# A change to a kernel

A Trainium2 kernel in raw Bass. Each change is traced through the code before it is run; then its result is given, and at the end why.

## The inputs

From the reference program:

~~~python
D_MODEL = 1024
BATCH = 1
SEQ = 256
DEPTH = 1
MIX = D_MODEL // 2
GM_CHUNK = 128
GM_GROUPS = 4
GM_GW = MIX // GM_GROUPS
CONV_WIDTH = 4
LRU_BLOCKS = 8
LRU_BW = MIX // LRU_BLOCKS
LRU_C = 8.0
N_HEADS = 8
HEAD_DIM = MIX // N_HEADS
N_KV = 2
HPG = N_HEADS // N_KV
CMP_LEN = 32
CMP_STRIDE = 16
SLC_LEN = 64
SLC_TOPN = 8
WIN = 512
Q_BLOCK = 128
NSA_Q = N_HEADS * HEAD_DIM
NSA_KV = N_KV * HEAD_DIM
POOL_WINDOWS = (2, 4, 8, 16)
POOL_GROUPS = len(POOL_WINDOWS)
POOL_GW = MIX // POOL_GROUPS
N_BRANCH = 4
N_GROUPS = 4
EXPERTS_PER_GROUP = 4
N_EXPERTS = N_GROUPS * EXPERTS_PER_GROUP
EXPERT_TOPK = 2
D_EXPERT = D_MODEL // 2
EPS = 1e-6
NEG_INF = -1e30
FORCE_SCORE = 1e6
IN_SPLITS = (MIX, MIX, MIX, MIX, NSA_Q, 6 * NSA_KV, 3 * N_HEADS, MIX, N_BRANCH * D_MODEL)
N_IN = sum(IN_SPLITS)
_gather_bg = jax.vmap(jax.vmap(_gather_blocks))
DEPTH_2 = 2
CHUNK = 64
HEAD_DIM_2 = 64
NORM_EPS = 1e-6
D_RWKV = D_MODEL // 2
N_RWKV_HEADS = D_RWKV // HEAD_DIM_2
D_CONV = D_MODEL // 2
def setup_inputs(seed=0):
    out = dict(first_inputs(seed))
    for name, value in second_inputs(seed + 1).items():
        if name != "x":
            out[name + "_2"] = value
    return out
def setup_inputs(seed=0):
    import zlib
    import numpy as np
    out = dict(_drawn_inputs(seed))
    spreads = {}
    factors = {'gm_norm_g': 8.0,
     'gm_b': 2.703,
     'lru_ba': 8.0,
     'lru_bx': 8.0,
     'cmp_pe': 8.0,
     'pool_scale': 2.914,
     'router_b_expert': 4.842,
     'a_lnx_g_2': 4.844,
     'a_lnx_b_2': 3.607,
     'b_ln_g_2': 3.477,
     'b_ln_b_2': 3.665,
     'c_q_norm_g_2': 7.591,
     'c_k_norm_g_2': 8.0,
     'router_b_group': 8.0}
    for name, (base, spread) in spreads.items():
        noise = np.random.default_rng([zlib.crc32(name.encode()), seed]).standard_normal(out[name].shape)
        drawn = base * np.exp(spread * noise) if base else spread * noise
        out[name] = jnp.asarray(drawn.astype(out[name].dtype))
    for name, factor in factors.items():
        out[name] = (out[name] * factor).astype(out[name].dtype)
    return out
~~~

## The kernel

This version passes the check below. Parts that the changes do not touch are left out, as marked.

~~~python
import numpy as np
import concourse.bass as bass
from concourse import mybir
from contextlib import ExitStack
FP32 = mybir.dt.float32
BF16 = mybir.dt.bfloat16
F32R = mybir.dt.float32r
ACT = mybir.ActivationFunctionType
ALU = mybir.AluOpType
AX = mybir.AxisListType
P = 128
D = 1024
T = 256
KD = D // P
# ... lines 15 to 17 left out
UNIT = 2048
# ... lines 19 to 21 left out
RING = 6
# ... lines 23 to 25 left out
N_HEADS, N_TYPES = 8, 3
N_CMP = 15
N_FOX = 16
# ... lines 29 to 108 left out
def pack(parts, given):
    out = np.zeros((P, sum(w for _, w in parts)), np.float32)
    table, _ = offsets(parts)
# ... lines 112 to 122 left out
def lay_out(a):
# ... lines 124 to 160 left out
    two = lambda v: np.concatenate([v, v]).reshape(P, 1)
# ... lines 162 to 173 left out
def build(nc, x_t, stream, small_1, cmp_w1, small_2, consts, out):
    n_units = stream.shape[0]
    assert n_units % RING == 0
    with ExitStack() as ctx:
# ... lines 178 to 180 left out
        def S(name):
            if name not in sems:
                sems[name] = ctx.enter_context(nc.semaphore("s_" + name))
            return sems[name]
        ring = sb("ring", [P, RING, UNIT])
# ... lines 186 to 188 left out
        X = sb("X", [P, KD, T])
        H = sb("H", [P, KD, T])
        SQ = sb("SQ", [P, KD, T])
        rstd = sb("rstd", [P, T])
# ... lines 193 to 203 left out
        bank = [ctx.enter_context(nc.psum_tensor(f"bank{n}", [P, 512], FP32)) for n in range(8)]
        def C(name, *dims):
            a, w = OFF_C[name]
            return con[:, a:a + w]
# ... lines 208 to 213 left out
        def tiles(ap, n):
            return ap.rearrange("p (m t) -> p m t", m=n)
# ... lines 216 to 223 left out
        cut = Carve(arena, ARENA)
# ... lines 225 to 228 left out
        mg = tiles(cut(4 * KD * T), 4 * KD)
        after_mg = cut.at
# ... lines 231 to 237 stand in the diff
        cw1_flat = cut(2 * 32 * HD)
# ... lines 239 to 245 stand in the diff
        late = arena[:, after_mg - 16 * T:after_mg]
# ... lines 247 to 249 left out
        v_c = cut(2 * HD)
# ... lines 251 to 260 stand in the diff
        gsum, rt_w2 = route[:, 56:64], route[:, 286:288]
        cut = Carve(arena, ARENA)
        kkt, qt, kh, bh = (tiles(cut(MT * T), MT) for _ in range(4))
        bon, gup = (tiles(cut(MT * T), MT) for _ in range(2))
# ... lines 265 to 271 left out
        cut = Carve(arena, ARENA, phase)
# ... lines 273 to 283 left out
        cut = Carve(arena, ARENA)
        fq = tiles(cut(2 * KD * T), 2 * KD)
        f_sq, f_rs = (tiles(cut(2 * 2 * T), 2) for _ in range(2))
        f_v = tiles(cut(TT * D), TT)
# ... lines 288 to 294 stand in the diff
            return tiny[:, at:at + width]
# ... lines 296 to 303 left out
        GROUPS = (["u0", "u1", "v0", "v1", "ga0", "ga1", "re0", "re1", "q0", "q1", "kvc", "ks", "vs", "kw", "vw",
                   "g24", "xd0", "xd1"] + [f"mg{n}" for n in range(16)])
        GI = {name: n for n, name in enumerate(GROUPS)}
        PARTS = ["ks", "kw", "g24"]
        FULL, unit = {}, 0
# ... lines 309 to 322 left out
        N_SLOTS = N_HEADS * N_TYPES
# ... lines 324 to 330 left out
        for name in GI:
            if FULL[name][0] in ("ab", "c"):
                FULL[name] = ("unit_used", D_UNITS[FULL[name][0]] + FULL[name][1])
        STEP0, SPLIT0 = {"moe": 0}, {"moe": 0}
        for n in range(4):
            STEP0[f"ffn{n}"] = MOE_STEPS + n * FFN_STEPS
# ... lines 337 to 345 stand in the diff
        def split_order(name, steps, eng, split, use):
            def trip(used, first, static, i=None, half=None):
                split(first, static, i)
                use(used, static % 2, half)
# ... lines 350 to 359 left out
            use(steps - 1, (steps - 1) % 2)
# ... lines 361 to 370 stand in the diff
            sp.dma_start(X[:, :, :], x_t.rearrange("(k p) t -> p k t", p=P)).then_inc(S("x"), 16)
            def load(s, unit):
                sp.dma_start(ring[:, s, :], unit.rearrange("a p n -> (a p) n")).then_inc(S(f"unit{s}"), 16)
# ... lines 374 to 380 left out
            with sp.Fori(0, n_units // RING - 1) as i:
                for s in range(RING):
                    sp.wait_ge(S("unit_used"), i * RING + s + 1)
                    load(s, stream[bass.ds(i * RING + (RING + s), 1), :, :])
            sp.wait_ge(S("out"), 1)
            sp.dma_start(out.rearrange("(k p) t -> p k t", p=P), X[:, :, :]).then_inc(S("stored"), 16)
            sp.wait_ge(S("stored"), 16)
        @block.gpsimd
        def _(pool):
            chain = [0]
            def link(ins):
                chain[0] += 1
                ins.then_inc(S("pool_chain"), 1)
                pool.wait_ge(S("pool_chain"), chain[0])
# ... lines 395 to 399 left out
            pool.wait_ge(S("proj_free"), GI["xd1"] + 1)
            link(pool.tensor_tensor(win_a[:, :, 1:16 + T], xd[:, :, 1:16 + T], xd[:, :, 0:15 + T], ALU.add))
            src, dst = win_a, win_b
            for m, w in enumerate(WINDOWS):
                if m < MT - 1:
                    link(pool.tensor_tensor(dst[:, m + 1:, w:16 + T], src[:, m + 1:, w:16 + T],
                                            src[:, m + 1:, 0:16 + T - w], ALU.add))
                first = C("pool_n").rearrange("p (m t) -> p m t", m=4)[:, m, :]
                link(pool.tensor_tensor(first_cols[:, m, :], src[:, m, 16:32], first, ALU.mult))
                link(pool.tensor_scalar(src[:, m, 16:16 + T], src[:, m, 16:16 + T], 1.0 / w, None, ALU.mult))
                link(pool.tensor_copy(src[:, m, 16:32], first_cols[:, m, :]))
# ... lines 411 to 417 stand in the diff
                b = h % 2
# ... lines 419 to 421 left out
                m = C("mask3")
# ... lines 423 to 426 left out
        def _(act):
            chain = [0]
            def link(ins):
                chain[0] += 1
# ... lines 431 to 437 stand in the diff
                src = bank[5 + n % 2][:, 0:dst.free_size()]
                if len(dst.shape) == 3:
                    src = tiles(src, dst.shape[1])
                act.activation(dst, src, func, scale=scale).then_inc(S("proj_free"), 1)
            def root_mean(name, scale=1.0 / D, eps=0, width=T):
# ... lines 443 to 468 left out
            act.wait_ge(S("proj_free"), GI["v1"] + 1)
            for t in range(TT):
                link(act.activation(tiles(v_junk, 2)[:, t, :], v1[:, t, :], ACT.Square, accum_out=v_ss[:, t:t + 1]))
            act.wait_ge(S("con"), 16)
            act.activation(v_rstd, v_ss, ACT.Sqrt, bias=C("eps")[:, 0:1], scale=1.0 / MIX).then_inc(S("v_sums"), 1)
# ... lines 474 to 487 stand in the diff
                act.wait_ge(S("pt_full"), n + 1)
                if n >= 2:
# ... lines 490 to 496 stand in the diff
                if j == 1:
                    act.wait_ge(S("side_full"), SI["hid"] + 1)
                    act.activation(hid_c[:, :, 0:N_CMP], tiles(bank[7][:, 0:32], 2)[:, :, 0:N_CMP], gelu).then_inc(S("side_free"), 1)
                if j == 2:
                    act.wait_ge(S("lam_abs"), 1)
                    act.activation(lam_z, lam_t, ACT.Exp, scale=-1.0).then_inc(S("lam_z"), 1)
                    act.wait_ge(S("lam_u"), 1)
                    act.activation(lam_l, lam_t, ACT.Ln).then_inc(S("lam_l"), 1)
                if j in (7, 8, 9, 10):
                    name, dst, bias = (("wa0", th_r, hb_a), ("wa1", th_r, hb_a), ("wx0", th_i, hb_x),
                                       ("wx1", th_i, hb_x))[j - 7]
                    act.wait_ge(S("side_full"), SI[name] + 1)
                    for t in range(2):
                        m = 2 * (j % 2 == 0) + t
                        ins = act.activation(dst[:, m, :], bank[7][:, t * T:(t + 1) * T], ACT.Tanh,
                                             bias=bias[:, m:m + 1], scale=0.5)
                    ins.then_inc(S("side_free"), 1)
                if j in (11, 12):
                    name = f"po{j - 11}"
                    act.wait_ge(S("side_full"), SI[name] + 1)
                    for t in range(2):
                        m = 2 * (j - 11) + t
                        ins = act.activation(yd[:, m, :], bank[7][:, t * T:(t + 1) * T], ACT.Copy,
                                             scale=P1("pool_s")[:, m:m + 1])
                    ins.then_inc(S("side_free"), 1)
                if j == 13:
                    act.wait_ge(S("log_a"), 1)
                    act.activation(th_i[:, :, :], th_r[:, :, :], ACT.Tanh).then_inc(S("tanh_l"), 1)
                    act.activation(th_r[:, :, :], th_r[:, :, :], ACT.Exp).then_inc(S("decay"), 1)
                if j == 15:
                    act.wait_ge(S("e_ok"), 1)
                    act.activation(e_b[:, :, :], e_b[:, :, :], ACT.Sqrt).then_inc(S("e_root"), 1)
# ... lines 529 to 536 stand in the diff
                lap = 16 * (unit // RING + 1)
                act.wait_ge(S(f"unit{unit % RING}"), lap if i is None else i * 16 + lap)
                act.wait_ge(S("unit_used"), n + (D_UNITS[name] - SPLIT + 1))
                act.activation(w_hi[:, unit % SPLIT, :], ring[:, unit % RING, :], ACT.Copy).then_inc(S("w_hi"), 1)
# ... lines 541 to 543 left out
            def h_rounded(n):
                for k in range(KD):
                    act.wait_ge(S("normed"), n * KD + k + 1)
                    act.activation(h_hi[:, k, :], H[:, k, :], ACT.Copy).then_inc(S("h_hi"), 1)
# ... lines 548 to 554 left out
            act.activation(gsum, gsum, ACT.Exp).then_inc(S("rt_e"), 1)
            act.wait_ge(S("rt_2"), 1)
            act.activation(rt_w2, rt_w2, ACT.Exp).then_inc(S("rt_e"), 1)
            def silu_steps(name, steps):
                u0 = D_UNITS[name]
                def use(s, parity, half=None):
                    act.wait_ge(S("unit_used"), u0 + 2 if isinstance(s, int) and s == 0 else s * 3 + (u0 + 1))
                    act.activation(sil[parity], tiles(bank[4 + 2 * parity][:, :], 2), ACT.Silu)\
                       .then_inc(S("silu_done"), 1)
                split_order(name, steps, act, lambda n, static, i=None: split(name, n, static, i), use)
            silu_steps("moe", MOE_STEPS)
            act.wait_ge(S("out_1"), 1)
# ... lines 567 to 583 stand in the diff
                h_rounded(3 + (first - 3) // 2)
                silu_steps(f"ffn{n}", FFN_STEPS)
# ... lines 586 to 596 left out
            act.activation(pp[0:HD, 12, :], pp[0:HD, 12, :], ACT.Tanh).then_inc(S("lora_in"), 1)
            act.activation(pp[:, 13, :], pp[:, 13, :], ACT.Tanh, scale=0.5).then_inc(S("lora_in"), 1)
# ... lines 599 to 602 left out
            for m in range(MT):
                act.activation(lw[:, m, :], bank[m // 2][:, (m % 2) * T:(m % 2 + 1) * T], ACT.Tanh,
                               bias=hd_base[:, m:m + 1], scale=0.5).then_inc(S("lora_out"), 1)
            for m in range(MT):
                act.activation(rate[:, m, :], bank[2 + m // 2][:, (m % 2) * T:(m % 2 + 1) * T], ACT.Tanh,
                               bias=hi_base[:, m:m + 1], scale=0.5).then_inc(S("lora_out"), 1)
            for n in range(2, 6):
                evac(f"ab{n}", pr[:, 2 * n:2 * n + 2, 1:1 + T], ACT.Copy)
            for n in range(2):
                act.wait_ge(S("side_full"), SI[f"gu{n}"] + 1)
                act.activation(gup[:, 2 * n:2 * n + 2, :], tiles(bank[7][:, :], 2), ACT.Copy).then_inc(S("side_free"), 1)
# ... lines 614 to 618 left out
            act.activation(e_p[:, :, :], e_p[:, :, :], ACT.Exp).then_inc(S("exps"), 1)
            act.activation(e_n[:, :, :], cum_l[:, :, :], ACT.Exp, scale=-1.0).then_inc(S("exps"), 1)
            act.wait_ge(S("kk_used"), 1)
            act.activation(e_l[:, :, :], cum_l[:, :, :], ACT.Exp).then_inc(S("exps"), 1)
# ... lines 623 to 647 left out
            act.activation(ctmp[:, :, :], cacc[:, :, :], ACT.Square).then_inc(S("ln_sq"), 1)
            root_mean("ln2", scale=1.0 / MIX, eps=2)
            act.wait_ge(S("ln_scaled"), 1)
            for m in range(MT):
                act.activation(H[:, MT + m, :], cacc[:, m, :], ACT.Silu, bias=P2("ln_b")[:, m:m + 1],
                               scale=P2("ln_g")[:, m:m + 1]).then_inc(S("y_conv"), 1)
            act.wait_ge(S("unit_used"), D_UNITS["ab_out"] + 1)
# ... lines 655 to 665 left out
            for n in range(8):
                act.wait_ge(S(FULL[f"c{n}"][0]), FULL[f"c{n}"][1])
                if n >= 2:
                    act.wait_ge(S("side_full"), SI[f"hs{n - 2}"] + 1)
                act.activation(f_sq[:, n % 2, :], bank[5 + GI[f"c{n}"] % 2][:, :], ACT.Square).then_inc(S("f_sq"), 1)
# ... lines 671 to 677 left out
            act.activation(fe[0:N_FOX, :], fa[0:N_FOX, :], ACT.Exp, scale=-1.0).then_inc(S("f_exp"), 1)
            act.wait_ge(S("f_one"), 1)
            act.activation(fl[0:N_FOX, :], fa[0:N_FOX, :], ACT.Ln).then_inc(S("f_log"), 1)
            for n in range(8):
                act.wait_ge(S("side_full"), SI[f"cb{n}"] + 1)
                act.activation(f_cum[:, 2 * n:2 * n + 2, :], tiles(bank[7][:, :], 2), ACT.Copy).then_inc(S("side_free"), 1)
            def fox_slot(n):
# ... lines 685 to 703 stand in the diff
            ffn(3, 13)
        @block.vector
        def _(dve):
            chain = [0]
            def link(ins):
                chain[0] += 1
                ins.then_inc(S("dve_chain"), 1)
                dve.wait_ge(S("dve_chain"), chain[0])
            def h_left(nth):
                for half in range(2):
                    ks = slice(4 * half, 4 * half + 4)
                    dve.wait_ge(S("h_hi"), nth * KD + 4 * half + 4)
# ... lines 716 to 725 left out
            def norm(n, side, gain, dst):
                dve.wait_ge(S("side_free"), SI[side] + 1)
                link(dve.reciprocal(rstd[:, :], rstd[:, :]))
                for k in range(KD):
                    dve.scalar_tensor_tensor(dst[:, k, :], X[:, k, :], gain[:, k:k + 1], rstd[:, :], ALU.mult,
                                             ALU.mult).then_inc(S("normed"), 1)
# ... lines 732 to 796 left out
            def soft_2(n):
                b, h, kind = n % 2, n // 3, n % 3
                dve.wait_ge(S("exp_done"), 2 * (n + 1))
                inv = inv_sum[:, 2 * b:2 * b + 2]
                link(dve.reciprocal(inv, row_sum[:, 2 * b:2 * b + 2]))
                link(dve.tensor_tensor(inv, inv, gates3[:, :, 3 * h + kind], ALU.mult))
                for t in range(TT):
                    i = inv[:, t:t + 1]
                    if kind == 0:
                        w = p_cmp[:, t * P:t * P + N_CMP]
# ... lines 807 to 813 stand in the diff
                link(dve.tensor_scalar(xc[:, m, :], rec[:, m, 0:T], w[:, m:m + 1], P1("conv_b")[:, m:m + 1],
# ... lines 815 to 848 left out
            def recur_3():
                dve.wait_ge(S("e_root"), 1)
                link(dve.scalar_tensor_tensor(xc[:, :, :], e_b[:, :, :], 0.5, xc[:, :, :], ALU.mult, ALU.mult))
                for m in range(MT):
# ... lines 853 to 859 stand in the diff
                    compressed()
                    lam_1()
                if j == 3:
                    lam_2()
                if 3 <= j <= 6:
                    conv(j - 3)
                if j == 12:
                    recur_1()
                if j == 14:
                    recur_2()
                if j == 15:
                    recur_3()
            def run_slot(n):
                if n < N_SLOTS:
# ... lines 874 to 881 stand in the diff
            for n in range(4):
                for half in range(2):
                    unit = 2 * n + half
                    dve.wait_ge(S("unit_used"), D_UNITS["branch"] + unit + 1)
                    for b in range(2):
                        d0 = 4 * half + 2 * b
                        dst = SQ if n == 0 else H
# ... lines 889 to 894 left out
            dve.tensor_scalar(H[:, :, :], SQ[:, :, :], 0.5, None, ALU.mult).then_inc(S("merged"), 1)
            def add_square(name, dst, src=None):
                for n in range(SQUARE):
                    dve.wait_ge(S("unit_used"), D_UNITS[name] + n + 1)
# ... lines 899 to 962 left out
            def hid_steps(name, steps, experts=False):
                s0 = STEP0[name]
                def use(s, parity, half=None):
                    dve.wait_ge(S("silu_done"), s + (s0 + 1))
                    up = tiles(bank[5 + 2 * parity][:, :], 2)
                    dve.tensor_tensor(hid, sil[parity], up, ALU.mult).then_inc(S("hid_32"), 1)
# ... lines 969 to 982 left out
            dve.wait_ge(S("unit_used"), D_UNITS["moe"] + 3 * MOE_STEPS)
# ... lines 984 to 987 left out
            norm(2, "norm2", P1("nf"), X)
            def add_normed(n, gain_index, half):
                gain = P2("n")[:, gain_index * KD:(gain_index + 1) * KD]
                if half:
                    link(dve.tensor_scalar(half_gain, gain, 0.5, None, ALU.mult))
# ... lines 993 to 1004 stand in the diff
                pre_norm(first, 6 * layer + place)
# ... lines 1006 to 1010 left out
            dve.wait_ge(S("normed"), 3 * KD)
# ... lines 1012 to 1015 left out
            def shift(n):
                dve.wait_ge(S("proj_free"), GI[f"ab{n}"] + 1)
                two = slice(2 * n, 2 * n + 2)
# ... lines 1019 to 1084 left out
            def conv_taps(count):
                for k in range(taps_done[0], min(taps_done[0] + count, CONV_B)):
                    for m in range(MT):
                        w = P2("conv_w")[:, MT * k + m:MT * k + m + 1]
                        src = glu[:, m, k:k + T]
# ... lines 1090 to 1177 left out
            def head_norm(n):
                dve.wait_ge(S("side_free"), SI[f"hs{n}"] + 1)
                link(dve.reciprocal(f_rs[:, n % 2, :], f_rs[:, n % 2, :]))
                gain = qg8 if n < 4 else P2("kg")
# ... lines 1182 to 1207 left out
            def fox_slot(n):
                if n < N_FOX:
# ... lines 1210 to 1214 left out
                    dve.tensor_tensor(fat_s[:, b, :], bank[b][:, 0:384], f_mc[:, b, :], ALU.add).then_inc(S("fsc_free"), 1)
# ... lines 1216 to 1220 left out
                if 1 <= n <= N_FOX:
                    b = (n - 1) % 2
                    dve.wait_ge(S("fexp_done"), 2 * n)
# ... lines 1224 to 1240 stand in the diff
            dve.tensor_copy(half_gain, half_gain).then_inc(S("out"), 1)
        @block.tensor
        def _(pe):
            def unit_ready(n, count=None):
                pe.wait_ge(S(f"unit{n % RING}"), 16 * (n // RING + 1) if count is None else count)
                return ring[:, n % RING, :].rearrange("p (k n) -> p k n", k=KD)
            def side_begin(name):
                if SI[name]:
                    pe.wait_ge(S("side_free"), SI[name])
# ... lines 1250 to 1257 stand in the diff
                n = GI[name]
                if n >= 2:
                    pe.wait_ge(S("proj_free"), n - 1)
                return bank[5 + n % 2]
            def project(ps, weights, src=H):
                for k in range(KD):
                    ins = pe.matmul(ps, weights(k), src[:, k, :], start=(k == 0), stop=(k == KD - 1))
                return ins
            def project_tokens(ps, weights, width):
                for t in range(TT):
                    for k in range(KD):
# ... lines 1269 to 1278 stand in the diff
            for name in ("u0", "u1", "v0", "v1", "ga0", "ga1", "re0", "re1", "q0", "q1", "kvc"):
                ps, w = group_begin(name), unit_ready(FULL[name][1] - 1)
                if name[0] == "v":
                    project_tokens(ps, lambda k: w[:, k, :], UC).then_inc(S("unit_used"), 1)
                else:
                    unit_channels(ps, w)
            for k_name, v_name in (("ks", "vs"), ("kw", "vw")):
# ... lines 1286 to 1292 left out
                project_tokens(ps, lambda k: w[:, k, P:2 * P], P).then_inc(S("unit_used"), 1)
            pe.wait_ge(S("sm1"), 16)
            w_gate = P1("w_gate").rearrange("p (k n) -> p k n", k=KD)
            project_tokens(group_begin("g24"), lambda k: w_gate[:, k, :], 24).then_inc(S("part_full"), 1)
# ... lines 1297 to 1332 left out
            def pairs(name, w, src, ready, count):
                ps = side_begin(name)
                pe.wait_ge(S(ready), count)
                for t in range(2):
# ... lines 1337 to 1343 stand in the diff
                    compress_hidden()
                if j == 3:
                    compress_out()
                if j in (7, 8):
                    pairs(f"wa{j - 7}", wa, xc, "xc", MT)
                if j in (9, 10):
# ... lines 1350 to 1356 stand in the diff
                ps = bank[n % 2]
# ... lines 1358 to 1369 left out
            def turn(n):
                pe.wait_ge(S("p_ok"), n + 1)
# ... lines 1372 to 1378 stand in the diff
            def values(n):
# ... lines 1380 to 1387 stand in the diff
                    ins = pe.matmul(o, v_c[:, g * HD:(g + 1) * HD], w[:, 0:T], start=True, stop=False)
                else:
                    v = vn[:, kind - 1, :].rearrange("p (t d) -> p t d", t=TT)[:, :, g * HD:(g + 1) * HD]
                    pe.matmul(o, v[:, 0, :], w[:, 0:T], start=False, stop=False)
                    ins = pe.matmul(o[:, P:T], v[:, 1, :], w[:, T:T + P], start=False, stop=(kind == 2))
                ins.then_inc(S("pv_done"), 1)
# ... lines 1394 to 1403 stand in the diff
                pe.wait_ge(S(ready[n][0]), ready[n][1])
                if n == 3:
                    pe.wait_ge(S("side_free"), SI["po1"] + 1)
                src = y
                for half in range(2):
# ... lines 1409 to 1418 left out
                    ins.then_inc(S("unit_used"), 1)
            def square(name, src, ready, count):
                pe.wait_ge(S(ready), count)
                for n in range(SQUARE):
# ... lines 1423 to 1425 left out
                    ins.then_inc(S("unit_used"), 1)
# ... lines 1427 to 1429 left out
            pe.wait_ge(S("normed"), 2 * KD)
            w_route = P1("w_route").rearrange("p (k n) -> p k n", k=KD)
            project_tokens(bank[7], lambda k: w_route[:, k, :], 20).then_inc(S("side_full"), 1)
            def gated(name, steps, last_side, nth):
# ... lines 1434 to 1437 left out
                def halves(ps, w, x_hi, x_lo, terms, first, h_ready=False):
# ... lines 1439 to 1502 left out
            def pre_norm(n):
                norm_sums(n, f"n{n}")
                pe.wait_ge(S("normed"), (3 + (n - 3) // 2 + 1) * KD)
# ... lines 1506 to 1511 left out
            def ab_unit(n):
                unit_channels(group_begin(f"ab{n}"), unit_ready(FULL[f"ab{n}"][1] - 1))
# ... lines 1514 to 1520 stand in the diff
                for m in range(MT):
                    ins = pe.matmul(bank[2 * half + m // 2][:, (m % 2) * T:(m % 2 + 1) * T],
# ... lines 1523 to 1535 left out
            def head_sums(name, src, ready, count):
                ps = side_begin(name)
                pe.wait_ge(S(ready), count)
                pe.matmul(ps[:, :], C("head1"), src, start=True, stop=True).then_inc(S("side_full"), 1)
# ... lines 1540 to 1665 left out
            project(ps[0:N_FOX, 0:T], lambda k: w_f[:, k, :]).then_inc(S("side_full"), 1)
            for n in range(8, 12):
                ps, w = group_begin(f"c{n}"), unit_ready(FULL[f"c{n}"][1] - 1)
                project_tokens(ps, lambda k: w[:, k, :], UC).then_inc(S("unit_used"), 1)
            pe.wait_ge(S("f_cum"), 1)
            for n in range(8):
                ps = side_begin(f"cb{n}")
                for c in range(2):
                    h = 2 * n + c
                    pick = C("ident")[0:N_FOX, h:h + 1].to_broadcast([N_FOX, P])
                    ins = pe.matmul(ps[:, c * T:(c + 1) * T], pick, fc[0:N_FOX, :], start=True, stop=True)
# ... lines 1677 to 1683 stand in the diff
                    if n >= 2:
                        pe.wait_ge(S("fsc_free"), n - 1)
                    for t in range(TT):
# ... lines 1687 to 1712 stand in the diff
INPUTS = ["x_t", "stream", "small_1", "cmp_w1", "small_2", "consts"]
# ... lines 1714 to 1727 left out
~~~

## The check

Each version is built for the chip and then run in the instruction-level simulator with its race detector on. The run must end, and the outputs must be finite and agree with the reference within bounds. A version can fail by a data race, a semaphore race, a deadlock, NaN or inf, wrong values, a read of memory that it has not written, or a refusal by the build. The simulator fills memory that was never written with NaN and refuses most reads of bytes that still belong to an earlier tile.

## Change 1, to the kernel above

~~~diff
--- before.py
+++ after.py
@@ -231,7 +231,8 @@
         q1 = tiles(cut(MT * T), MT)
         xd = tiles(cut(MT * (16 + T)), MT)
         rec = tiles(cut(MT * 260), MT)
-        kvc = tiles(cut(2 * T), 2)
+        kvc_flat = cut(2 * T)
+        kvc = tiles(kvc_flat, 2)
         kd = tiles(cut(4 * T), 4)
         vn = tiles(cut(2 * TT * P), 2)
         v1 = tiles(cut(TT * MIX), TT)
@@ -239,7 +240,8 @@
         cw1 = cw1_flat.rearrange("p (c l e) -> p c l e", c=2, l=32)
         xc, th_r, th_i, e_b = (tiles(cw1_flat[:, n * 1024:(n + 1) * 1024], MT) for n in range(4))
         att_sp = cut(4 * 384)
-        att_s, att_p = tiles(att_sp[:, 0:768], 2), tiles(att_sp[:, 768:1536], 2)
+        att_s = tiles(att_sp[:, 0:768], 2)
+        att_p = [att_sp[:, 768:1152], att_sp[:, 1152:1536], kvc_flat[:, 0:384]]
         att_t = tiles(cut(2 * 384), 2)
         p_cmp = cut(2 * P)
         kpe = att_sp[:, 0:2 * 32 * 16].rearrange("p (c l n) -> p c l n", c=2, l=32)
@@ -251,10 +253,10 @@
         gates3 = tiles(cut(TT * 24), TT)
         v_junk = SQ[:, 4:8, :].rearrange("p k t -> p (k t)")
         first_cols = tiles(cut(4 * 16), 4)
-        junk = cut(T)
         cut = Carve(gated_32, GATED_32)
         sil = [tiles(cut(2 * T), 2) for _ in range(2)]
         hid = tiles(cut(2 * T), 2)
+        scratch = (sil[0], sil[1])
         comb_all = tiles(cut(N_EXP * T), N_EXP)
         route = cut(512)
         route_pick = tiles(route[:, 112:144], 2)
@@ -288,7 +290,8 @@
         f_gate = tiles(cut(KD * T), KD)
         f_cum = tiles(cut(N_FOX * T), N_FOX)
         f_mc = tiles(cut(2 * 384), 2)
-        fat_s, fat_p, fat_t = (tiles(cut(2 * 384), 2) for _ in range(3))
+        fat_s, fat_t = (tiles(cut(2 * 384), 2) for _ in range(2))
+        fat_p = tiles(cut(3 * 384), 3)
         f_o = tiles(cut(KD * T), KD)
         fz, fa, fe, fl, fc, fm = (cut(T) for _ in range(6))
         def small(at, width):
@@ -337,9 +340,9 @@
             SPLIT0[f"ffn{n}"] = 3 * STEP0[f"ffn{n}"]
         SQ0 = {"w_out": 0, "ab_out": SQUARE, "c_out": 2 * SQUARE}
         def fox_schedule(run_slot, run_gate):
-            for n in range(N_FOX + 2):
-                if n < 4:
-                    run_gate(n)
+            for n in range(N_FOX + 3):
+                if n < 8:
+                    run_gate(n // 2, n % 2)
                 run_slot(n)
         def up_count(name, s):
             return s * 3 + (D_UNITS[name] + 1)
@@ -361,10 +364,12 @@
             split(3 * steps - 1, 3 * steps - 1)
         def schedule(run_slot, run_mg):
             for j in range(16):
-                run_mg(j)
-                if j >= 3:
-                    for n in (2 * (j - 3), 2 * (j - 3) + 1):
-                        run_slot(n)
+                for half in range(2):
+                    run_mg(j, half)
+                    if j >= 3:
+                        run_slot(2 * (j - 3) + half)
+            for n in range(26, N_SLOTS + 3):
+                run_slot(n)
         block = ctx.enter_context(nc.Block())
         @block.sync
         def _(sp):
@@ -411,7 +416,7 @@
                 pool.tensor_tensor(xd[:, m, 16:16 + T], src[:, m, 16:16 + T], xd[:, m, 16:16 + T], ALU.subtract)\
                     .then_inc(S("pooled"), 1)
                 src, dst = dst, src
-            pool.wait_ge(S("added"), 1)
+            pool.wait_ge(S("added"), 4)
             link(pool.memset(pr[:, :, 0:1], 0.0))
             pool.memset(glu[:, :, 0:CONV_B - 1], 0.0).then_inc(S("zeroed_2"), 1)
             for h in range(N_FOX):
@@ -431,7 +436,9 @@
                 ins.then_inc(S("act_chain"), 1)
                 act.wait_ge(S("act_chain"), chain[0])
             def squares(n):
-                act.activation(SQ[:, :, :], X[:, :, :], ACT.Square).then_inc(S("squares"), 1)
+                for b in range(4):
+                    act.activation(SQ[:, 2 * b:2 * b + 2, :], X[:, 2 * b:2 * b + 2, :], ACT.Square)\
+                       .then_inc(S("squares"), 1)
             def evac(name, dst, func, scale=1.0):
                 n = GI[name]
                 act.wait_ge(S(FULL[name][0]), FULL[name][1])
@@ -474,14 +481,14 @@
             def exp(n):
                 act.wait_ge(S("max_ok"), n + 1)
                 b = n % 2
-                if n >= 2:
-                    act.wait_ge(S("pt_full"), n - 1)
+                if n >= 3:
+                    act.wait_ge(S("pt_full"), n - 2)
                 for t in range(TT):
                     if n % 3 == 0:
                         dst, src = p_cmp[:, t * P:t * P + N_CMP], att_s[:, b, t * 16:t * 16 + N_CMP]
                     else:
                         a, z = (0, P) if t == 0 else (P, 3 * P)
-                        dst, src = att_p[:, b, a:z], att_s[:, b, a:z]
+                        dst, src = att_p[n % 3][:, a:z], att_s[:, b, a:z]
                     act.activation(dst, src, ACT.Exp, bias=neg_max[:, 2 * b + t:2 * b + t + 1],
                                    accum_out=row_sum[:, 2 * b + t:2 * b + t + 1]).then_inc(S("exp_done"), 1)
             def weights_out(n):
@@ -490,7 +497,9 @@
                     act.wait_ge(S("pv_done"), n - 1)
                 w = 2 * P if n % 3 == 0 else 3 * P
                 act.activation(att_t[:, n % 2, 0:w], bank[2 + n % 2][:, 0:w], ACT.Copy).then_inc(S("pt_free"), 1)
-            def run_mg(j):
+            def run_mg(j, half):
+                if not half:
+                    return
                 if j == 8:
                     act.wait_ge(S("pooled"), MT)
                 evac(f"mg{j}", mg[:, 2 * j:2 * j + 2, :], ACT.Tanh, scale=0.5)
@@ -529,8 +538,8 @@
             def run_slot(n):
                 if n < N_SLOTS:
                     exp(n)
-                if 1 <= n <= N_SLOTS:
-                    weights_out(n - 1)
+                if 2 <= n < N_SLOTS + 2:
+                    weights_out(n - 2)
             schedule(run_slot, run_mg)
             def split(name, n, static, i=None):
                 unit = D_UNITS[name] + static
@@ -567,17 +576,19 @@
             squares(2)
             root_mean("norm2")
             def pre_norm(n):
-                if n > 3:
-                    act.wait_ge(S("added"), (n - 3) // 2)
-                else:
-                    act.wait_ge(S("normed"), 3 * KD)
-                squares(n)
+                for b in range(4):
+                    if n > 3:
+                        act.wait_ge(S("added"), 4 * ((n - 3) // 2 - 1) + b + 1)
+                    else:
+                        act.wait_ge(S("normed"), 2 * KD + 2 * b + 2)
+                    act.activation(SQ[:, 2 * b:2 * b + 2, :], X[:, 2 * b:2 * b + 2, :], ACT.Square)\
+                       .then_inc(S("squares"), 1)
                 root_mean(f"n{n}")
             def post_norm(n, full):
                 for b in range(4):
                     act.wait_ge(S("unit_used"), full[b])
-                    ins = act.activation(SQ[:, 2 * b:2 * b + 2, :], tiles(bank[b][:, :], 2), ACT.Square)
-                ins.then_inc(S("squares"), 1)
+                    act.activation(SQ[:, 2 * b:2 * b + 2, :], tiles(bank[b][:, :], 2), ACT.Square)\
+                       .then_inc(S("squares"), 1)
                 root_mean(f"n{n}")
             def ffn(n, first, follows=None):
                 pre_norm(first)
@@ -685,19 +696,20 @@
                 if n < N_FOX:
                     b = n % 2
                     act.wait_ge(S("fmax_ok"), n + 1)
-                    if n >= 2:
-                        act.wait_ge(S("fpt_full"), n - 1)
+                    if n >= 3:
+                        act.wait_ge(S("fpt_full"), n - 2)
                     for t, (a, z) in enumerate(((0, P), (P, 3 * P))):
-                        act.activation(fat_p[:, b, a:z], fat_s[:, b, a:z], ACT.Exp,
+                        act.activation(fat_p[:, n % 3, a:z], fat_s[:, b, a:z], ACT.Exp,
                                        bias=neg_max[:, 2 * b + t:2 * b + t + 1],
                                        accum_out=row_sum[:, 2 * b + t:2 * b + t + 1]).then_inc(S("fexp_done"), 1)
-                if 1 <= n <= N_FOX:
-                    act.wait_ge(S("fpt_full"), n)
-                    if n >= 3:
-                        act.wait_ge(S("fpv_done"), n - 2)
-                    act.activation(fat_t[:, (n - 1) % 2, :], bank[2 + (n - 1) % 2][:, 0:384], ACT.Copy)\
+                if 2 <= n < N_FOX + 2:
+                    act.wait_ge(S("fpt_full"), n - 1)
+                    if n >= 4:
+                        act.wait_ge(S("fpv_done"), n - 3)
+                    act.activation(fat_t[:, n % 2, :], bank[2 + n % 2][:, 0:384], ACT.Copy)\
                        .then_inc(S("fpt_free"), 1)
-            fox_schedule(fox_slot, lambda j: evac(f"c{12 + j}", f_gate[:, 2 * j:2 * j + 2, :], ACT.Tanh, scale=0.5))
+            fox_schedule(fox_slot, lambda j, half: half and evac(f"c{12 + j}", f_gate[:, 2 * j:2 * j + 2, :], ACT.Tanh,
+                                                                 scale=0.5))
             act.wait_ge(S("unit_used"), D_UNITS["ffn3"])
             split_first("ffn3")
             post_norm(12, squares_out("c_out"))
@@ -807,7 +819,7 @@
                         ins = dve.scalar_tensor_tensor(w, w, i, tiles(C("cmp_01"), 2)[:, t, 0:N_CMP], ALU.mult, ALU.mult)
                     else:
                         a, z = (0, P) if t == 0 else (P, 3 * P)
-                        ins = dve.tensor_scalar(att_p[:, b, a:z], att_p[:, b, a:z], i, None, ALU.mult)
+                        ins = dve.tensor_scalar(att_p[n % 3][:, a:z], att_p[n % 3][:, a:z], i, None, ALU.mult)
                 ins.then_inc(S("p_ok"), 1)
             def conv(m):
                 w = P1("conv_w")
@@ -853,7 +865,9 @@
                     ins = dve.tensor_tensor_scan(e_b[:, m, :], th_r[:, m, :], xc[:, m, :], 0.0, ALU.mult, ALU.add)
                 link(ins)
                 dve.tensor_tensor(gate[:, :, :], gate[:, :, :], e_b[:, :, :], ALU.mult).then_inc(S("y_b"), 1)
-            def run_mg(j):
+            def run_mg(j, half):
+                if not half:
+                    return
                 if j < 2:
                     gmlp(j)
                 if j == 2:
@@ -874,8 +888,8 @@
                     soft_1(n)
                 if 1 <= n <= N_SLOTS:
                     soft_2(n - 1)
-                if n >= 2 and (n - 2) % 6 == 5:
-                    p = (n - 2) // 6
+                if n >= 3 and (n - 3) % 6 == 5:
+                    p = (n - 3) // 6
                     dve.wait_ge(S("pv_done"), 6 * (p + 1))
                     dve.tensor_copy(yc[:, p, :], bank[4][:, (p % 2) * T:(p % 2) * T + T]).then_inc(S("o_free"), 1)
             schedule(run_slot, run_mg)
@@ -993,12 +1007,16 @@
                     gain = half_gain
                 dve.wait_ge(S("side_free"), SI[f"n{n}"] + 1)
                 link(dve.reciprocal(rstd[:, :], rstd[:, :]))
-                for k in range(KD):
-                    ins = dve.scalar_tensor_tensor(SQ[:, k, :], bank[k // 2][:, (k % 2) * T:(k % 2 + 1) * T],
-                                                   gain[:, k:k + 1], rstd[:, :], ALU.mult, ALU.mult)
-                link(ins)
-                dve.tensor_tensor(X[:, :, :], X[:, :, :], SQ[:, :, :], ALU.add).then_inc(S("added"), 1)
-                dve.wait_ge(S("added"), (n - 2) // 2)
+                for b in range(4):
+                    two = scratch[b % 2]
+                    for c in range(2):
+                        k = 2 * b + c
+                        ins = dve.scalar_tensor_tensor(two[:, c, :], bank[b][:, c * T:(c + 1) * T], gain[:, k:k + 1],
+                                                       rstd[:, :], ALU.mult, ALU.mult)
+                    link(ins)
+                    dve.tensor_tensor(X[:, 2 * b:2 * b + 2, :], X[:, 2 * b:2 * b + 2, :], two, ALU.add)\
+                       .then_inc(S("added"), 1)
+                dve.wait_ge(S("added"), 4 * ((n - 2) // 2))
             def pre_norm(n, gain_index):
                 norm(n, f"n{n}", P2("n")[:, gain_index * KD:(gain_index + 1) * KD], H)
             def ffn(n, first, layer, place, follows=None):
@@ -1224,17 +1242,17 @@
                     inv = inv_sum[:, 2 * b:2 * b + 2]
                     link(dve.reciprocal(inv, row_sum[:, 2 * b:2 * b + 2]))
                     link(dve.tensor_scalar(inv, inv, 0.5, None, ALU.mult))
+                    p3 = fat_p[:, (n - 1) % 3, :]
                     for t, (a, z) in enumerate(((0, P), (P, 3 * P))):
-                        ins = dve.tensor_scalar(fat_p[:, b, a:z], fat_p[:, b, a:z], inv[:, t:t + 1], None, ALU.mult)
+                        ins = dve.tensor_scalar(p3[:, a:z], p3[:, a:z], inv[:, t:t + 1], None, ALU.mult)
                     ins.then_inc(S("fp_ok"), 1)
-                if n >= 3 and n % 2 == 1:
-                    p = (n - 3) // 2
+                if n >= 4 and n % 2 == 0:
+                    p = (n - 4) // 2
                     dve.wait_ge(S("fpv_done"), 2 * (p + 1))
-                    if p == 0:
-                        dve.wait_ge(S("proj_free"), GI["c15"] + 1)
+                    dve.wait_ge(S("proj_free"), GI[f"c{12 + p // 2}"] + 1)
                     dve.scalar_tensor_tensor(f_o[:, p, :], f_gate[:, p, :], 1.0, bank[4][:, (p % 2) * T:(p % 2 + 1) * T],
                                              ALU.add, ALU.mult).then_inc(S("fo_free"), 1)
-            fox_schedule(fox_slot, lambda j: None)
+            fox_schedule(fox_slot, lambda j, half: None)
             split_first("ffn3")
             add_normed(12, 9, False)
             ffn(3, 13, 1, 4)
@@ -1250,8 +1268,9 @@
                 return bank[7]
             def norm_sums(n, name):
                 side_begin(name)
-                pe.wait_ge(S("squares"), n + 1)
                 for k in range(KD):
+                    if k % 2 == 0:
+                        pe.wait_ge(S("squares"), 4 * n + k // 2 + 1)
                     ins = pe.matmul(bank[7][:, 0:T], C("ones"), SQ[:, k, :], start=(k == 0), stop=(k == KD - 1))
                 ins.then_inc(S("side_full"), 1)
             def group_begin(name):
@@ -1269,10 +1288,17 @@
                         ins = pe.matmul(ps[:, t * width:(t + 1) * width], H[:, k, t * P:(t + 1) * P], weights(k),
                                         start=(k == 0), stop=(k == KD - 1))
                 return ins
-            def unit_channels(ps, w):
-                for c in range(2):
+            def unit_channels(ps, w, halves=(0, 1)):
+                for c in halves:
                     ins = project(ps[:, c * T:(c + 1) * T], lambda k: w[:, k, c * P:(c + 1) * P])
-                ins.then_inc(S("unit_used"), 1)
+                if c == 1:
+                    ins.then_inc(S("unit_used"), 1)
+            def half_unit(name, half):
+                n = FULL[name][1] - 1
+                if half == 0:
+                    unit_channels(group_begin(name), unit_ready(n), (0,))
+                else:
+                    unit_channels(bank[5 + GI[name] % 2], ring[:, n % RING, :].rearrange("p (k n) -> p k n", k=KD), (1,))
             pe.wait_ge(S("con"), 16)
             norm_sums(0, "norm0")
             pe.wait_ge(S("normed"), KD)
@@ -1337,7 +1363,10 @@
                     m = 2 * int(name[-1]) + t
                     ins = pe.matmul(ps[:, t * T:(t + 1) * T], w[:, m, :], src[:, m, :], start=True, stop=True)
                 ins.then_inc(S("side_full"), 1)
-            def run_mg(j):
+            def run_mg(j, half):
+                if half:
+                    half_unit(f"mg{j}", 1)
+                    return
                 if j in (1, 2):
                     gmlp(j - 1)
                 if j == 2:
@@ -1350,7 +1379,7 @@
                     pairs(f"wx{j - 9}", wx, xc, "xc", MT)
                 if j in (11, 12):
                     pairs(f"po{j - 11}", pool_w, xd[:, :, 16:16 + T], "pooled", MT)
-                unit_channels(group_begin(f"mg{j}"), unit_ready(FULL[f"mg{j}"][1] - 1))
+                half_unit(f"mg{j}", 0)
             def scores(n):
                 h, kind = n // 3, n % 3
                 hp, g = slice(HD * (h % 2), HD * (h % 2) + HD), h // 4
@@ -1372,7 +1401,7 @@
                 if n >= 2:
                     pe.wait_ge(S("pt_free"), n - 1)
                 ps = bank[2 + n % 2]
-                src = p_cmp if n % 3 == 0 else att_p[:, n % 2, :]
+                src = p_cmp if n % 3 == 0 else att_p[n % 3]
                 for b in range(2 if n % 3 == 0 else 3):
                     ins = pe.transpose(ps[:, b * P:(b + 1) * P], src[:, b * P:(b + 1) * P], C("ident"))
                 ins.then_inc(S("pt_full"), 1)
@@ -1380,8 +1409,8 @@
                 h, kind = n // 3, n % 3
                 g, pair = h // 4, h // 2
                 pe.wait_ge(S("pt_free"), n + 1)
-                if n % 6 == 0 and pair >= 2:
-                    pe.wait_ge(S("o_free"), pair - 1)
+                if n % 6 == 0 and pair >= 1:
+                    pe.wait_ge(S("o_free"), pair)
                 o = bank[4][HD * (h % 2):HD * (h % 2) + HD, (pair % 2) * T:(pair % 2) * T + T]
                 w = att_t[:, n % 2, :]
                 if kind == 0:
@@ -1394,10 +1423,10 @@
             def run_slot(n):
                 if n < N_SLOTS:
                     scores(n)
-                if 1 <= n <= N_SLOTS:
-                    turn(n - 1)
-                if n >= 2:
-                    values(n - 2)
+                if 2 <= n < N_SLOTS + 2:
+                    turn(n - 2)
+                if n >= 3:
+                    values(n - 3)
             schedule(run_slot, run_mg)
             ready = {0: ("zeroed", 1), 1: ("y_b", 1), 2: ("o_free", MT), 3: ("side_free", SI["po1"] + 1)}
             for n, y in ((0, u), (1, gate), (2, yc), (3, yd)):
@@ -1514,7 +1543,7 @@
             for n in (6, 0, 1):
                 ab_unit(n)
             pe.wait_ge(S("sm2"), 16)
-            pe.wait_ge(S("added"), 1)
+            pe.wait_ge(S("added"), 4)
             pe.wait_ge(S("lora_in"), 1)
             for half in range(2):
                 h = slice(HD * half, HD * half + HD)
@@ -1677,7 +1706,7 @@
                 ins.then_inc(S("side_full"), 1)
             pe.wait_ge(S("hn_done"), 8)
             pe.wait_ge(S("proj_free"), GI["c11"] + 1)
-            pe.wait_ge(S("added"), 4)
+            pe.wait_ge(S("added"), 16)
             def fox_slot(n):
                 if n < N_FOX:
                     h = slice(HD * (n % 2), HD * (n % 2) + HD)
@@ -1687,26 +1716,26 @@
                         ins = pe.matmul(bank[n % 2][:, P * t:P * t + P + P * t], fq[h, n // 2, t * P:(t + 1) * P],
                                         fq[h, KD + n // 2, 0:P * (t + 1)], start=True, stop=True)
                     ins.then_inc(S("fsc_full"), 1)
-                if 1 <= n <= N_FOX:
-                    b = (n - 1) % 2
-                    pe.wait_ge(S("fp_ok"), n)
-                    if n >= 3:
-                        pe.wait_ge(S("fpt_free"), n - 2)
+                if 2 <= n < N_FOX + 2:
+                    b = n % 2
+                    pe.wait_ge(S("fp_ok"), n - 1)
+                    if n >= 4:
+                        pe.wait_ge(S("fpt_free"), n - 3)
                     for a in range(3):
-                        ins = pe.transpose(bank[2 + b][:, a * P:(a + 1) * P], fat_p[:, b, a * P:(a + 1) * P], C("ident"))
+                        ins = pe.transpose(bank[2 + b][:, a * P:(a + 1) * P], fat_p[:, (n - 2) % 3, a * P:(a + 1) * P],
+                                           C("ident"))
                     ins.then_inc(S("fpt_full"), 1)
-                if n >= 2:
-                    h, b = n - 2, n % 2
-                    pe.wait_ge(S("fpt_free"), n - 1)
+                if n >= 3:
+                    h, b = n - 3, (n - 3) % 2
+                    pe.wait_ge(S("fpt_free"), n - 2)
                     pair = h // 2
-                    if h % 2 == 0 and pair >= 2:
-                        pe.wait_ge(S("fo_free"), pair - 1)
+                    if h % 2 == 0 and pair >= 1:
+                        pe.wait_ge(S("fo_free"), pair)
                     o = bank[4][HD * (h % 2):HD * (h % 2) + HD, (pair % 2) * T:(pair % 2) * T + T]
                     pe.matmul(o, f_v[:, 0, h * HD:(h + 1) * HD], fat_t[:, b, 0:T], start=True, stop=False)
                     pe.matmul(o[:, P:T], f_v[:, 1, h * HD:(h + 1) * HD], fat_t[:, b, T:T + P], start=False, stop=True)\
                         .then_inc(S("fpv_done"), 1)
-            fox_schedule(fox_slot,
-                         lambda j: unit_channels(group_begin(f"c{12 + j}"), unit_ready(FULL[f"c{12 + j}"][1] - 1)))
+            fox_schedule(fox_slot, lambda j, half: half_unit(f"c{12 + j}", half))
             square("c_out", f_o, "fo_free", KD)
             norm_sums(12, "n12")
             ffn(3, 13)
~~~

### Trace

1. Hunks in order.
 - `kvc_flat`: names the 512 columns behind `kvc`.
 - `att_p`: becomes three slices; the third is `kvc_flat[:, 0:384]`.
 - `junk` goes; `scratch = (sil[0], sil[1])` is added.
 - `fat_p`: three 384-column slots.
 - `fox_schedule`, `schedule`: a unit is issued in two halves, and there is one more trailing slot.
 - Pool: `added` 1 to 4.
 - ACT `squares`, `pre_norm`, `post_norm`: four increments per norm.
 - ACT `exp`, `weights_out`, `run_mg`, fox slot: deeper pipeline, work at half 1.
 - DVE `soft_2`, `run_mg`, yc copy, `add_normed`, fox slot.
 - PE `norm_sums`, `unit_channels`/`half_unit`, `turn`, `values`, `run_slot`, `added` waits, fox slot.

2. Buffers in the attention. `att_p[n % 3]` is used only when `n % 3` is 1 or 2, so slot 0 of the list is idle; kind 0 uses `p_cmp`. `exp(n)` now waits `pt_full >= n - 2`, which `turn(n-3)` supplies. For n=5 that is 3, `turn(2)`, the last reader of `att_p[2]`. For n=3, `pt_full >= 1` is `turn(0)`, the last reader of `p_cmp`. Each exp of kind 1 or 2 writes 0:128 and 128:384, so the transpose reads only written columns. The reuse distance matches the wait.

3. Does `att_p[2]` overwrite `kvc` while it is wanted? The first write is `exp(2)` at j=4, after `max_ok >= 3`. That comes from DVE `soft_1(2)`, which follows PE's `scores(2)`. PE issues `compress_hidden` at j=2 and `compress_out` at j=3 before it, and DVE's `compressed()` is earlier in its own program. The exact kvc reads are left out, but those that produce compressed keys lie before this chain. No printed later read exists.

4. The statistics buffers are still two deep. `exp(n)` writes `row_sum[2b]`, formerly protected through `turn(n-2)`. With the weaker wait, what protects it? `max_ok >= n+1` is raised by `soft_1(n)` in DVE slot n, and `soft_2(n-2)` ran in DVE slot n-1 with its reciprocal linked. `soft_2(n-2)` also waited `exp_done >= 2(n-1)`, so `att_s[b]` and `neg_max` are free when `soft_1(n)` rewrites them. The Trainium skill gives the VectorE queue as strict FIFO (PSUM page), and the link supplies the completion wait.

5. Attention counts at n=2, 8, 25, 26. n=2: PE `scores(2)`, `turn(0)` on `p_ok >= 1`. n=8: `turn(6)` needs `p_ok` 7 (DVE slot 7) and `pt_free` 5 (ACT slot 6); `values(5)` needs `pt_free` 6 from ACT slot 7, whose `turn(5)` was in PE slot 7. n=25: `turn(23)`, `values(22)`, `weights_out(23)`. n=26, from `range(26, N_SLOTS + 3)`: `values(23)`, and DVE copies p=3 since (26-3)%6 is 5. All 24 are covered.

6. Bank 4. `values(6)` now waits `o_free >= 1`. That is PE slot 9; the DVE copy of pair 0 is in slot 8 and waits `pv_done >= 6`, met by `values(5)` in PE slot 8. DVE reaches it after `soft_1(8)` and `soft_2(7)`, whose inputs come from PE slot 8's `scores` and ACT slot 7. No cycle, and the DVE read no longer overlaps the next pair's writes to the bank.

7. Halved units. `group_begin` and `unit_ready` run at half 0; half 1 writes columns 256:512 of the same bank and alone increments `unit_used`. Slots between use banks 0 to 4. Its `start=True` clears bits of the first half, whose group is finished; the data stays (PSUM page). The ring slot is released only after half 1's last matmul, and ACT evacuates on that count. This closes.

8. Moving ACT and DVE side work to half 1: could it deadlock? At j=2 ACT waits `lam_u`, raised by DVE `lam_1()` at j=2, ahead of DVE slot 0. Slot 0 has only `soft_1(0)`, needing `scores(0)`. PE before that does `compress_out` (its `hid_c` comes from ACT j=1), half 0 of `mg3` (`group_begin` needs the evacuation of `mg1`, ACT j=1) and `scores(0)`. None needs ACT past `evac("mg2")`, as far as printed. The left-out waits in `soft_1` and `scores` cannot be checked; `soft_2` starts at slot 1.

9. Later couplings. PE `pairs` at j=7 waits `xc`=4: `conv(3)` is DVE j=6 half 1, before. At j=8 `side_begin` needs `wa0` freed by ACT j=7 half 1; ACT reaches it after slot 8, whose `weights_out(6)` needs `turn(6)` in PE slot 8. At j=15 DVE waits `e_root`; ACT's `e_ok` came from DVE j=14, and `evac("mg15")` needs PE half 1, which follows PE slot 24 with `turn(22)` and `values(21)`, both fed from slot 23. All progress.

10. Norm semaphores. `squares` gains 4 per norm; `norm_sums(n)` waits 4n+1 to 4n+4 at k=0,2,4,6. Pre-norm 5 waits `added` b+1; pre-norm 13 waits 16+b+1, matching add_normed(12), which raises 17 to 20. For n=3, `normed >= 16+2b+2` covers X tiles 2b and 2b+1. Fox waits 16, four residual adds (4, 6, 8, 10). The final DVE wait is 4·6=24. `root_mean` rewrites `rstd` only after all four squares, hence after the last add or normed tile. SQ is rewritten only after the post-norm sum was evacuated, because the adds need that rstd.

11. `scratch` in `add_normed`. b=0 and b=2 share `sil[0]`. Before b=2's first write DVE has waited `link` at b=1, which follows the b=0 add on the FIFO engine, so that read is over. The add at b reads after its own link. Against ACT: DVE consumed each Silu through `silu_done` before the final norm, and the next FFN's Silu needs matmuls of H, normed by DVE after the adds. Operands are SBUF, with one PSUM input per instruction.

12. Fox. `exp(n)` waits `fpt_full >= n-2`, the transpose of n-3. Slot 4: `turn` of 2 needs `fp_ok` 3 and `fpt_free` 1, values of 1 need `fpt_free` 2; DVE p=0 then waits `fpv_done` 2. Slot 5: head 2 waits `fo_free` 1. n=18: head 15, and p=7. ACT writes `fat_t[n%2]` for index n-2, PE reads `(n-3)%2`. `f_gate[p]` comes from group c12+p//2, exactly the wait used. `row_sum` is covered as in step 4, through `fmax_ok`.

13. Space and names. `fat_p` adds 384 columns. The printed C-phase cuts come to 20352 columns; the printed cuts of the first carve, from `mg` through `p_cmp`, already reach 21072 in the same arena, so it fits unless left-out cuts intervene. No printed line uses `junk` after its removal.

14. Ranking. No fault is established. The riskiest new access is the exp write into `kvc_flat`, closed by `max_ok` behind the compression work. Unseen waits on `added`, `squares` or `junk` remain the residue. The forecast is a pass.

Verdict before the run: it passes the check (chance of passing: 83 in 100).

### Result

The version passed the check.

## Why change 1 passed

A near version failed with a data race:

~~~text
PsumBankConflict: PSUM bank conflict (core 0): PE WRITE(bank4) and the earlier DVE READ(bank4) both use PSUM bank 4, partitions 0-31, and nothing orders them: the earlier instruction is DVE instruction #128 and engine PE is only synchronized with DVE instructions through #127.
Prior Instruction I-1767 : DVE TensorCopy wait:S[s_pv_done]>=6 out=[dt.float32@arena_set+2048:[[26520, 128], [1, 256]]] in=[dt.float32@bank4_set:[[512, 128], [1, 256]]]  update:S[s_o_free]++1
[cut]
~~~

From that version to this one:

~~~diff
--- before.py
+++ after.py
@@ -1250,6 +1250,5 @@
                     p = (n - 4) // 2
                     dve.wait_ge(S("fpv_done"), 2 * (p + 1))
-                    if p == 0:
-                        dve.wait_ge(S("proj_free"), GI["c15"] + 1)
+                    dve.wait_ge(S("proj_free"), GI[f"c{12 + p // 2}"] + 1)
                     dve.scalar_tensor_tensor(f_o[:, p, :], f_gate[:, p, :], 1.0, bank[4][:, (p % 2) * T:(p % 2 + 1) * T],
                                              ALU.add, ALU.mult).then_inc(S("fo_free"), 1)
@@ -1411,6 +1410,6 @@
                 g, pair = h // 4, h // 2
                 pe.wait_ge(S("pt_free"), n + 1)
-                if n % 6 == 0 and pair >= 2:
-                    pe.wait_ge(S("o_free"), pair - 1)
+                if n % 6 == 0 and pair >= 1:
+                    pe.wait_ge(S("o_free"), pair)
                 o = bank[4][HD * (h % 2):HD * (h % 2) + HD, (pair % 2) * T:(pair % 2) * T + T]
                 w = att_t[:, n % 2, :]
@@ -1731,6 +1730,6 @@
                     pe.wait_ge(S("fpt_free"), n - 2)
                     pair = h // 2
-                    if h % 2 == 0 and pair >= 2:
-                        pe.wait_ge(S("fo_free"), pair - 1)
+                    if h % 2 == 0 and pair >= 1:
+                        pe.wait_ge(S("fo_free"), pair)
                     o = bank[4][HD * (h % 2):HD * (h % 2) + HD, (pair % 2) * T:(pair % 2) * T + T]
                     pe.matmul(o, f_v[:, 0, h * HD:(h + 1) * HD], fat_t[:, b, 0:T], start=True, stop=False)
~~~

The most fragile place is PSUM bank 4. Pair 0 occupies columns 0:256 and pair 1 columns 256:512, but the Trainium skill's PSUM page says two engines collide by bank and quadrant, even on disjoint columns.

Before the change, DVE copied pair 0 in slot 7. `values(6)` followed `turn(7)` in PE slot 8, which waited `p_ok >= 8`, raised by `soft_2(7)` in DVE slot 8, after the copy. That wait ordered the two indirectly.

Now the copy is in DVE slot 8, just after `soft_2(7)`. `turn(7)` precedes `values(6)` in PE slot 9, so its `p_ok >= 8` covers DVE only up to the instruction before the copy. The near version's `pair >= 2` skipped pair 1. The message fits exactly: PE synchronized through #127, while the copy waiting `s_pv_done>=6` is #128. The PE write is likely the first matmul of `values(6)`; the message is cut before it.

`pe.wait_ge(S("o_free"), pair)` with `pair >= 1` closes this. `fo_free` closes the same gap in the fox part (not run). The old `c15` wait at p=0 would stall DVE slot 4 while PE held back `c15`, whose halves are issued at n=6 and 7: PE slot 5 would wait for `fo_free` 1, and even without that wait PE slot 6 would wait for `fp_ok` 5 from DVE slot 5. The per-pair gate wait avoids that deadlock (not run).

On a chip. No chip run of this version is shown, and a pass in the simulator leaves that open.

The trace in hindsight. The forecast was right. Step 6 decided it: `values(6)` waits `o_free >= 1`, so the copy comes first. It did not say that `turn(7)` had stopped covering the copy, and step 14 ranked the `kvc_flat` write as riskiest instead. Its "no longer overlaps" is wrong about the starting kernel, where the `p_ok` wait of `turn(7)` already kept the two apart.

Step 13 is false: "cuts come to 20352" should be 21376 columns (4096+2048+2048+2048+4096+768+1536+1152+2048+1536). That exceeds the 21072 it was compared with, so "so it fits" did not follow. The message's access pattern shows a row of 26520 for the arena, which does hold 21376.

Steps 3, 8, 10 and 13 leaned on left-out lines: the kvc reads, `soft_1` and `scores` waits, `root_mean`, and unseen cuts. The pass settles these doubts for the checker only.

To carry over. When a pipeline is deepened by a slot, recheck every PSUM bank shared by two halves: a wait that ordered the evacuation before the next write only indirectly may now cover one instruction too few, and awaiting the evacuation's own semaphore then closes the gap.
